# A change to a kernel

A Trainium2 kernel in raw Bass for eight cores. Each change is traced through the code before it is run; then its result is given, and at the end why.

## The inputs

From the reference program:

~~~python
D_MODEL = 1024
BATCH = 8
SEQ = 4096
DEPTH = 1
N_HEADS = 8
HEAD_DIM = 64
D_ATTN = N_HEADS * HEAD_DIM
BLOCK = 256
TOPK = 3
Q_CHUNK = 32
NUM_BUCKETS = 32
MAX_DISTANCE = 128
D_RNN = D_MODEL
RNN_BLOCKS = 16
RNN_BLOCK_DIM = D_RNN // RNN_BLOCKS
CONV_WIDTH = 4
LRU_C = 8.0
D_FF = 4 * D_MODEL
EPS = 1e-6
IN_SPLITS = (D_ATTN, D_ATTN, D_ATTN, D_RNN, D_RNN, D_MODEL, D_MODEL)
D_IN = sum(IN_SPLITS)
kernel_name = "hybrid_moba_rglru_gated_block"
def setup_inputs(seed: int = 0) -> dict:
    key = jax.random.key(seed)
    ks = jax.random.split(key, 20)
    L, D = DEPTH, D_MODEL
    nrm = lambda k, shape, s: jax.random.normal(k, shape, jnp.float32) * s
    u = jax.random.uniform(ks[13], (L, D_RNN), jnp.float32, minval=0.9, maxval=0.999)
    sa = u ** (1.0 / LRU_C)
    lam = jnp.log(sa) - jnp.log1p(-sa)
    return {
        "x": nrm(ks[0], (BATCH, SEQ, D), 1.0),
        "norm1_w": 1.0 + nrm(ks[1], (L, D), 0.02),
        "w_in": nrm(ks[2], (L, D, D_IN), D ** -0.5),
        "b_gate": nrm(ks[3], (L, 2, D), 0.1),
        "q_norm_w": 1.0 + nrm(ks[4], (L, HEAD_DIM), 0.02),
        "k_norm_w": 1.0 + nrm(ks[5], (L, HEAD_DIM), 0.02),
        "rel_bias": nrm(ks[6], (NUM_BUCKETS, N_HEADS), 0.2),
        "conv_w": nrm(ks[7], (L, CONV_WIDTH, D_RNN), CONV_WIDTH ** -0.5),
        "conv_b": nrm(ks[8], (L, D_RNN), 0.02),
        "w_rg_a": nrm(ks[9], (L, RNN_BLOCKS, RNN_BLOCK_DIM, RNN_BLOCK_DIM), RNN_BLOCK_DIM ** -0.5),
        "b_rg_a": nrm(ks[10], (L, D_RNN), 0.1),
        "w_rg_i": nrm(ks[11], (L, RNN_BLOCKS, RNN_BLOCK_DIM, RNN_BLOCK_DIM), RNN_BLOCK_DIM ** -0.5),
        "b_rg_i": nrm(ks[12], (L, D_RNN), 0.1),
        "lru_lambda": lam,
        "w_proj_attn": nrm(ks[14], (L, D_ATTN, D), D_ATTN ** -0.5),
        "w_proj_rnn": nrm(ks[15], (L, D_RNN, D), D_RNN ** -0.5),
        "w_out": nrm(ks[16], (L, D, D), D ** -0.5),
        "norm2_w": 1.0 + nrm(ks[17], (L, D), 0.02),
        "w_ff1": nrm(ks[18], (L, D, D_FF), D ** -0.5),
        "w_ff2": nrm(ks[19], (L, D_FF, D), D_FF ** -0.5),
    }
~~~

## The kernel

This version passes the check below. Parts that the changes do not touch are left out, as marked.

~~~python
import os
import math
import contextlib
import numpy as np
import ml_dtypes
import concourse.bass as bass
import concourse.mybir as mybir
from concourse.bass_utils import run_bass_kernel_spmd
F32 = mybir.dt.float32
BF16 = mybir.dt.bfloat16
AF = mybir.ActivationFunctionType
ALU = mybir.AluOpType
AX = mybir.AxisListType
S, D, NH, DH = 4096, 1024, 8, 64
DIN, DFF = 5632, 4096
NT, CH, NCH, TPC = 32, 512, 8, 4
NB = 16
EPS = 1e-6
NEG = -30000.0
NCORES = 8
class Prog:
    ENGS = ('sync', 'scalar', 'vector', 'gpsimd', 'tensor')
    LAT = 200.0
    def __init__(self):
        self.ops = []
        self.barriers = []
        self.nowaw = set()
        self.fam = []
        self.dbg = None
        self.alias = {}
        self.run = {}
        self.bind = {}
        self.pool = (5, 6, 7)
    def add(self, eng, fn, reads=(), writes=(), dsem=None, cost=100.0, nbytes=0, nowaw=False, fam=None):
        self.ops.append((eng, fn, tuple(reads), tuple(writes), dsem, float(cost), nbytes))
        self.fam.append(fam)
        if nowaw:
            self.nowaw.add(len(self.ops) - 1)
        return len(self.ops) - 1
    def barrier(self):
        self.barriers.append(len(self.ops))
# ... lines 42 to 79 left out
    def _schedule(self, deps, window):
# ... lines 81 to 89 left out
        LAT = self.LAT
# ... lines 91 to 216 left out
    def emit(self, nc, final_wait_keys=(), window=256):
# ... lines 218 to 239 left out
        def skip(j, i):
            return (ops[j][0] == 'tensor' and ops[i][0] == 'tensor'
                    and ops[j][4] is None and ops[i][4] is None)
# ... lines 243 to 272 left out
        for sname in sem_names:
            sems[sname] = stack.enter_context(nc.semaphore(sname.replace(':', '_')))
# ... lines 275 to 305 left out
                def _(e):
                    run_engine('sync', e)
                @block.scalar
                def _(e):
                    run_engine('scalar', e)
                @block.vector
                def _(e):
                    run_engine('vector', e)
                @block.gpsimd
                def _(e):
                    run_engine('gpsimd', e)
                @block.tensor
                def _(e):
                    run_engine('tensor', e)
class Late:
    def __init__(self, gid, fn):
        self.gid = gid
        self.fn = fn
        self.rep = fn(5)
        self.shape = self.rep.shape
        self.dtype = self.rep.dtype
    def __getitem__(self, k):
        return Late(self.gid, lambda b: self.fn(b)[k])
    def rearrange(self, pat, **kw):
        return Late(self.gid, lambda b: self.fn(b).rearrange(pat, **kw))
class Banks:
    def __init__(self, aps):
        self.aps = aps
    def __getitem__(self, i):
        return self.aps[i] if i < 1000 else Late(i, lambda b: self.aps[b])
class Arena:
    def __init__(self, t, nbytes):
        self.t = t
        self.cap = nbytes
        self.off = 0
    def mark(self):
        return self.off
    def reset(self, m):
        self.off = m
    def at(self, off, free_shape, dtype):
        keep, self.off = self.off, off
        v = self.alloc(free_shape, dtype)
        self.off = keep
        return v
    def alloc(self, free_shape, dtype):
        esz = 4 if dtype == F32 else 2
        nel = 1
        for s_ in free_shape:
            nel *= s_
        nbytes = nel * esz
        off = (self.off + 63) // 64 * 64
        assert off + nbytes <= self.cap, ("arena overflow", off, nbytes, self.cap)
        self.off = off + nbytes
        v = self.t[:, off // 2:(off + nbytes) // 2]
        if dtype == F32:
            v = v.bitcast(F32)
        if len(free_shape) == 2:
            v = v.rearrange("p (a b) -> p a b", a=free_shape[0], b=free_shape[1])
        elif len(free_shape) == 3:
            v = v.rearrange("p (a b c) -> p a b c", a=free_shape[0], b=free_shape[1], c=free_shape[2])
        return v
def _t5_bucket(n):
    n = np.maximum(n, 0)
    nf = np.maximum(n, 1).astype(np.float32)
    large = 16 + (np.log(nf / np.float32(16)) / np.float32(math.log(8.0)) * np.float32(16)).astype(np.int32)
    large = np.minimum(large, 31)
    return np.where(n < 16, n, large)
def _host_consts():
# ... lines 374 to 376 left out
    G = np.zeros((33, 384), np.float32)
# ... lines 378 to 386 left out
    E = np.zeros((NH, 16, S), np.float32)
# ... lines 388 to 401 left out
def build_nc(debug=False, phases=(1, 2, 3)):
    nc = bass.Bass("TRN2", target_bir_lowering=False)
    dt_in = lambda name, shape, dt=F32: nc.dram_tensor(name, list(shape), dt, kind="ExternalInput").ap()
# ... lines 405 to 415 left out
    wrga_d = dt_in("w_rg_a", [16, 64, 64])
    wrgi_d = dt_in("w_rg_i", [16, 64, 64])
    cid_d = dt_in("c_identb", [128, 128], BF16)
    cJ_d = dt_in("c_J", [128, 128], BF16)
    cG_d = dt_in("c_G", [33, 384])
    cE_d = dt_in("c_E", [NH, 16, S], BF16)
    cm_d = dt_in("c_mtab", [128, 512], BF16)
    out_d = nc.dram_tensor("out", [NCH, 8, 128, CH], F32, kind="ExternalOutput").ap()
    dram = lambda name, shape, dt=BF16: nc.dram_tensor(name, list(shape), dt, kind="Internal").ap()
    scr_w = dram("scr_w", [NH, 384])
    scr_k = dram("scr_k", [NH, 80, S])
# ... lines 427 to 437 left out
    P = Prog()
    ARENA_BYTES = 212480
    st = contextlib.ExitStack()
    with st:
        arena_t = st.enter_context(nc.sbuf_tensor("arena", [128, ARENA_BYTES // 2], BF16))
        AR = Arena(arena_t, ARENA_BYTES)
        psum_t = st.enter_context(nc.psum_tensor("bank", [128, 4096], F32))
        bankf = [psum_t[:, i * 512:(i + 1) * 512] for i in range(8)]
        bankb = Banks([b.bitcast(BF16) for b in bankf])
        bankf = Banks(bankf)
        def _fsize(ap):
            n_ = 1
            for d_ in ap.shape[1:]:
                n_ *= d_
            return n_
        def op(eng, meth, reads, writes, cost=None, **kw):
            if cost is None:
                if eng == 'tensor':
                    nmov = _fsize(kw['rhs']) if 'rhs' in kw else 128
                    cost = max(nmov, 128) / 2.4 + 6.0
                    if 'rhs' in kw and kw['rhs'].dtype == F32:
                        cost *= 5
                else:
                    ref_ap = kw.get('out', kw.get('ap', kw.get('in_')))
                    nel = _fsize(ref_ap)
                    if eng == 'scalar':
                        cost = nel * 0.8333 + (98.0 if ref_ap.dtype == BF16 else 170.0)
                        for o_ in ('scale', 'bias'):
                            if o_ in kw and not isinstance(kw[o_], float):
                                cost += 89.0
                    elif eng == 'vector':
                        f_ = 1.04
                        if meth in ('tensor_tensor', 'scalar_tensor_tensor', 'tensor_reduce'):
                            f_ = 1.08
                            if meth == 'tensor_reduce':
                                nel = _fsize(kw['in_'])
                        elif meth == 'tensor_tensor_scan':
                            f_ = 2.2
                        elif kw.get('in_', kw.get('in0', ref_ap)).dtype == BF16 and ref_ap.dtype == BF16:
                            f_ = 0.52
                        cost = nel * f_ + 145.0
                    else:
                        f_ = 2.3 if meth == 'tensor_tensor' else 1.0
                        cost = nel * f_ + 150.0
            fam = None
            if eng == 'scalar' and 'func' in kw:
                fam = {AF.Exp: 'exp', AF.Tanh: 'tanh', AF.Ln: 'ln', AF.Sqrt: 'sqrt'}.get(kw['func'])
            late = [k_ for k_ in kw if isinstance(kw[k_], Late)]
            def go(e):
                a_ = dict(kw)
                for k_ in late:
                    a_[k_] = kw[k_].fn(P.bind[kw[k_].gid])
                return getattr(e, meth)(**a_)
            return P.add(eng, go, reads, writes, cost=cost, fam=fam)
        def dma(q, out, in_, dsem, reads, writes, nowaw=False, run=2048, **kw):
            esz = 4 if in_.dtype == F32 else 2
            nb = esz * in_.shape[0] * _fsize(in_)
            i = P.add(q, lambda e, kw=kw: e.dma_start(out=out, in_=in_, **kw), reads, writes, dsem=dsem,
                      cost=(1200.0 if q == 'gpsimd' else 400.0), nbytes=nb, nowaw=nowaw)
            P.run[i] = run
            return i
        K = 1024
# ... lines 500 to 509 left out
        qkcol = AR.alloc([2], F32)
        qkw = AR.alloc([1], F32)
        ssqk = AR.alloc([2, 16], F32)
        kmsum = AR.alloc([4, 2], F32)
        kmT = AR.alloc([4, 32], BF16)
        gm = AR.alloc([NH, 16], F32)
        top8 = AR.alloc([NH, 8], F32)
        maskb = AR.alloc([NH, 16], BF16)
        wbda = AR.alloc([8, 128], BF16)
        wbdi = AR.alloc([8, 128], BF16)
        sq = AR.alloc([1024], F32)
        nsq = [sq[:, 0:512], sq[:, 512:1024]]
        nacc = [AR.alloc([CH], F32) for _ in range(2)]
        nrs = nacc[0]
        qk = [AR.alloc([512], BF16) for _ in range(2)]
        kst = AR.alloc([4, CH], BF16)
        qst = AR.alloc([4, CH], BF16)
        maskT = AR.alloc([CH], BF16)
        vst = AR.alloc([NH, TPC, 128], BF16)
        NPT = 4
        PT = [AR.alloc([1024], BF16) for _ in range(NPT)]
        NG = 6
        kg = [AR.alloc([1024], BF16) for _ in range(NG)]
        vg = [AR.alloc([1024], BF16) for _ in range(NG)]
        qb = [AR.alloc([CH], BF16) for _ in range(2)]
        oT = [AR.alloc([CH], BF16) for _ in range(2)]
        rden = AR.alloc([CH], F32)
        BT = AR.alloc([NH, 256], BF16)
        hT = AR.alloc([8, CH], BF16)
        r0 = (AR.off + 63) // 64 * 64
        AR.reset(r0)
        NR = 2
        xr, cv, cvb, rr, ii, aa, gq = [], [], [], [], [], [], []
        for _ in range(NR):
            xr.append(AR.alloc([CH + 3], F32))
            cv.append(AR.alloc([CH], F32))
            cvb.append(AR.alloc([CH], BF16))
            rr.append(AR.alloc([CH], F32))
# ... lines 548 to 551 left out
        oaT = AR.alloc([4, CH], BF16)
        t1 = AR.alloc([CH], F32)
        t2 = AR.alloc([CH], F32)
        mT = AR.alloc([8, CH], BF16)
        xres = nsq
        r1 = AR.off
        u0 = (AR.off + 63) // 64 * 64
        AR.reset(u0)
        uT = AR.alloc([32, CH], BF16)
        x1T = AR.at(u0, [8, CH], F32)
        xT = AR.at(u0 + 16 * K, [8, CH], F32)
        hX = AR.at(u0, [8, CH], BF16)
        NWS = 5
        ws = [AR.alloc([4096], BF16) for _ in range(NWS)]
        build_nc.sbuf = (AR.off, ARENA_BYTES)
        xk = lambda m: ['uT%d' % (16 + 2 * m), 'uT%d' % (17 + 2 * m)]
        x1k = lambda m: ['uT%d' % (2 * m), 'uT%d' % (2 * m + 1)]
        hTk = ['hT%d' % i for i in range(8)]
        mTk = ['mT%d' % i for i in range(8)]
        wfree = list(range(NWS))
        wused = {}
        def take(nm, img, n_):
            if nm in wused:
                return wused[nm]
            i = wfree.pop(0)
            wused[nm] = i
            dma('sync', ws[i][:, 0:n_], img, 'ld_ws%d' % i, ['im_' + nm], ['ws%d' % i])
            return i
        def done(nm):
            wfree.append(wused.pop(nm))
        AR.reset(r0)
        stg = [AR.alloc([4096], F32) for _ in range(3)]
        assert AR.off <= r1, (AR.off, r1)
        AR.reset(u0)
        tabx = AR.alloc([NH], F32)
        Gs = AR.alloc([384], F32)
        Js = AR.alloc([128], BF16)
        wrow = AR.alloc([384], BF16)
        hk = AR.alloc([8, 256], BF16)
        for i in range(16):
            P.alias['uT%d' % i] = ['tabx', 'Gs', 'Js', 'wrow', 'hk']
        stk = ['stg%d_%d' % (j, pc) for j in range(3) for pc in range(4)]
        for i in range(NR):
            for nm in ('xr', 'xrh', 'cv', 'cvb', 'rr', 'ii', 'aa', 'gq'):
                P.alias['%s%d' % (nm, i)] = stk
        for nm in ['ornT%d' % i for i in range(8)] + mTk + ['oaT', 't1', 't2']:
            P.alias[nm] = stk
        def xslot(c):
            return (x1T, x1k, 'y') if c == 1 else (xT, xk, 'x')
        def hslot(c):
            return {1: (mT, 'mT'), 2: (hX, 'uT')}.get(c, (hT, 'hT'))
        def load_xT(c, parts=1):
            xt, xkk, nm = xslot(c)
            for pc in range(parts):
                w_ = 8 // parts
                keys = [k_ for m in range(pc * w_, (pc + 1) * w_) for k_ in xkk(m)]
                dma('sync', xt[:, pc * w_:(pc + 1) * w_, :], xT_d[c][:, pc * w_:(pc + 1) * w_, :], nm + 'T%d' % pc, [], keys)
        def load_stage(j):
            for pc in range(4):
                dma('sync', stg[j][:, pc * 1024:(pc + 1) * 1024], wqkv_d[j][:, pc * 1024:(pc + 1) * 1024], 'stg%d_%d' % (j, pc), [], ['stg%d_%d' % (j, pc)])
        def conv_stage(j):
            i = wfree.pop(0)
            wused['qkv%d' % j] = i
            for pc in range(4):
                ce = ('scalar', 'vector')[pc % 2]
                op(ce, 'copy' if ce == 'scalar' else 'tensor_copy', ['stg%d_%d' % (j, pc)], ['ws%d' % i], out=ws[i][:, pc * 1024:(pc + 1) * 1024],
                   in_=stg[j][:, pc * 1024:(pc + 1) * 1024])
        def keep_stage(j):
            i = wused['qkv%d' % j]
            dma('sync', img_qkv[j], ws[i], 'iq%d' % j, ['ws%d' % i], ['im_qkv%d' % j])
        op('vector', 'memset', [], ['tabx'], ap=tabx[32:33, :], constant=NEG)
        op('vector', 'memset', [], ['onesf'], ap=onesf, constant=1.0)
        load_xT(0, 4)
        dma('gpsimd', nwc, nw_d, 'c0b', [], ['nwc'])
        dma('gpsimd', tabx[0:32, :], relb_d, 'c1a', ['tabx'], ['tabx'])
        dma('gpsimd', Gs[0:33, :], cG_d, 'c1b', [], ['Gs'])
        dma('gpsimd', Js, cJ_d, 'c1c', [], ['Js'])
        dma('sync', identb, cid_d, 'c0a', [], ['identb'])
        for j in range(3):
            load_stage(j)
        dma('gpsimd', qkcol, qk_d, 'c0e', [], ['qkcol'])
        dma('gpsimd', mtab, cm_d.rearrange("p (a b c) -> p a b c", a=2, b=16, c=16), 'c0d', [], ['mtab'])
        dma('gpsimd', scr_k[:, 64:80, :], cE_d, 'c4', [], ['kE'])
        dma('gpsimd', pvec, pvec_d.rearrange("p (t j) -> p t j", t=8, j=11), 'c0c', [], ['pvec'])
        op('tensor', 'matmul', ['tabx', 'Gs'], ['B7'], out=bankf[7][0:8, 0:384], lhsT=tabx[0:33, :], rhs=Gs[0:33, :], start=True, stop=True)
        op('vector', 'tensor_copy', ['B7'], ['wrow'], out=wrow[0:8, :], in_=bankf[7][0:8, 0:384])
        dma('gpsimd', scr_w, wrow[0:8, :], 'c2', ['wrow'], ['scr_w'])
        dma('gpsimd', hk, bass.AP(scr_w.tensor, 0, [[1, 128], [384, 8], [1, 256]]), 'c3', ['scr_w'], ['hk'])
        op('gpsimd', 'memset', [], ['vst'], ap=vst.rearrange("p a b c -> p (a b c)"), constant=1.0)
        op('vector', 'memset', [], ['kmT'], ap=kmT.rearrange("p a b -> p (a b)"), constant=0.0)
        op('vector', 'memset', [], ['halo'], ap=halo.rearrange("p a b -> p (a b)"), constant=0.0)
        op('vector', 'memset', [], ['hstate'], ap=hstate, constant=0.0)
        op('gpsimd', 'memset', [], ['wbda'], ap=wbda.rearrange("p a b -> p (a b)"), constant=0.0)
        op('gpsimd', 'memset', [], ['wbdi'], ap=wbdi.rearrange("p a b -> p (a b)"), constant=0.0)
        casts = []
        for src, img, nm, n_ in ((wrnn_d, img_rnn, 'rnn', 4), (wgat_d, img_gat, 'gat', 8), (wout_d, img_o, 'o', 2), (w1_d, img_1, 'w1_', 8), (w2_d, img_2, 'w2_', 8)):
            for i in range(n_):
                casts.append((nm + str(i), src[i][:, :, 0:512], img[i].rearrange("p (a b) -> p a b", b=512)))
        def cast_next(mark=None):
            if casts:
                nm, src, img = casts.pop(0)
                dma('gpsimd', img, src, 'im_' + nm, [mark] if mark else [], ['im_' + nm])
        gctr = [0]
        dctr = [999]
        gset = [(0, 1, 2, 3, 4, 5, 6)]
        pvset = [(4, 5)]
        def gb():
            gctr[0] += 1
            if gset[0] is None:
                dctr[0] += 1
                return dctr[0]
            return gset[0][gctr[0] % len(gset[0])]
        def norm_square(m, src, skeys):
            d_, dk = (nacc[m], 'nacc%d' % m) if m < 2 else (nsq[m % 2], 'nsq%d' % (m % 2))
            op('scalar', 'activation', skeys, [dk], out=d_, in_=src, func=AF.Square)
            if m >= 2:
                op('gpsimd' if m % 2 else 'vector', 'tensor_tensor', ['nacc%d' % (m % 2), dk], ['nacc%d' % (m % 2)], out=nacc[m % 2], in0=nacc[m % 2], in1=d_, op=ALU.add)
        def norm_stat():
            bk = gb()
            op('vector', 'tensor_tensor', ['nacc0', 'nacc1'], ['nacc0'], out=nacc[0], in0=nacc[0], in1=nacc[1], op=ALU.add)
            op('tensor', 'matmul', ['nacc0', 'onesf'], ['B%d' % bk], out=bankf[bk], lhsT=onesf, rhs=nacc[0], start=True, stop=True)
            op('scalar', 'activation', ['B%d' % bk], ['nacc0'], out=nrs, in_=bankf[bk], func=AF.Ln, scale=1.0 / D, bias=EPS)
            op('scalar', 'activation', ['nacc0'], ['nacc0'], out=nrs, in_=nrs, func=AF.Exp, scale=-0.5)
        def norm_apply(m, src, skeys, wcol, dst, dkey):
            op('vector', 'scalar_tensor_tensor', skeys + ['nacc0', 'nwc'], [dkey], out=dst, in0=src, scalar=nwc[:, wcol:wcol + 1], in1=nrs, op0=ALU.mult, op1=ALU.mult)
        def FE_norm(c, first=False):
            L = []
            if not first:
                L.append((0.1, lambda: load_xT(c)))
            for m in range(8):
                L.append((0.1, lambda m=m: norm_square(m, xslot(c)[0][:, m, :], xslot(c)[1](m))))
            L.append((2.5, norm_stat))
            return L
        def FE_apply(c):
            xt, xkk, _ = xslot(c)
            ht, hk_ = hslot(c)
            for m in range(8):
                norm_apply(m, xt[:, m, :], xkk(m), m, ht[:, m, :], hk_ + '%d' % m)
            if c:
                dma('sync', scr_h[c], ht.rearrange("p a b -> p (a b)"), 'sh' + hk_, [hk_ + '%d' % m for m in range(8)], ['scr_h%d' % c])
        fctr = [0]
        def fproj(c, tl, nm):
            ht, hk_ = hslot(c)
            bk = gb()
            w_ = wused[nm]
            for dt_ in range(8):
                op('tensor', 'matmul', [hk_ + '%d' % dt_, 'ws%d' % w_], ['B%d' % bk], out=bankf[bk], lhsT=ht[:, dt_, tl * 128:(tl + 1) * 128],
                   rhs=ws[w_][:, dt_ * 512:(dt_ + 1) * 512], start=(dt_ == 0), stop=(dt_ == 7))
            return bk
        def fnormT(bk):
            i = fctr[0] % 2
            fctr[0] += 1
            sk, qk_k, ss = 'nsq%d' % i, 'qk%d' % i, 'ss%d' % i
            op('scalar', 'activation', ['B%d' % bk], [sk], out=nsq[i], in_=bankf[bk], func=AF.Square)
            op('vector', 'tensor_reduce', [sk], [ss], out=ssqk[:, i, 0:8], in_=nsq[i].rearrange("p (a b) -> p a b", a=8, b=64), axis=AX.X, op=ALU.add)
            op('scalar', 'activation', [ss], [ss], out=ssqk[:, i, 8:16], in_=ssqk[:, i, 0:8], func=AF.Ln, scale=1.0 / DH, bias=EPS)
            op('scalar', 'activation', [ss], [ss], out=ssqk[:, i, 0:8], in_=ssqk[:, i, 8:16], func=AF.Exp, scale=-0.5)
            op('vector', 'tensor_tensor', ['B%d' % bk, ss], [qk_k], out=qk[i].rearrange("p (a b) -> p a b", a=8, b=64),
               in0=bankf[bk].rearrange("p (a b) -> p a b", a=8, b=64), in1=ssqk[:, i, 0:8].unsqueeze(2).to_broadcast([128, 8, 64]), op=ALU.mult)
            bt = gb()
            for pr in range(4):
                op('tensor', 'transpose', [qk_k, 'identb'], ['B%d' % bt], out=bankb[bt][:, pr * 128:(pr + 1) * 128], in_=qk[i][:, pr * 128:(pr + 1) * 128], identity=identb)
            return bt
        def FE_k(c, tl):
            bt = fnormT(fproj(c, tl, 'qkv1'))
            op('vector', 'tensor_scalar', ['B%d' % bt, 'qkw'], ['kst%d' % tl], out=kst[:, :, tl * 128:(tl + 1) * 128],
               in0=bankb[bt][:, 0:512].rearrange("p (a b) -> p a b", a=4, b=128), scalar1=qkw[:, 0:1], scalar2=None, op0=ALU.mult)
            if tl == 3:
                kk = ['kst%d' % i for i in range(4)]
                kd = scr_k.rearrange("(a two) p s -> two p a s", two=2)
                for two in range(2):
                    dma('sync', kd[two][0:64, :, c * CH:(c + 1) * CH], kst[two * 64:two * 64 + 64], 'sk%d' % two, kk, ['dk%d_%d' % (c, two)], run=1024)
                op('vector', 'tensor_reduce', kk, ['kmsum'], out=kmsum, in_=kst.rearrange("p a (b s) -> p a b s", b=2, s=256), axis=AX.X, op=ALU.add)
                for two in range(2):
                    op('vector', 'tensor_scalar', ['kmsum'], ['kmT%d_%d' % (c, two)], out=kmT[two * 64:two * 64 + 64, :, two * 16 + 2 * c:two * 16 + 2 * c + 2],
                       in0=kmsum[two * 64:two * 64 + 64], scalar1=1.0 / 256, scalar2=None, op0=ALU.mult)
        def FE_q(c, tl):
            b = 2 * c + tl // 2
            bt = fnormT(fproj(c, tl, 'qkv0'))
            sl = slice(tl * 128, (tl + 1) * 128)
            op('vector', 'tensor_copy', ['B%d' % bt], ['qst%d' % tl, 'fe%d_%d' % (c, tl)], out=qst[:, :, sl], in_=bankb[bt][:, 0:512].rearrange("p (a b) -> p a b", a=4, b=128))
            if b >= 3:
                bg = gb()
                gk = 'B%d' % bg
                for pr in range(4):
                    op('tensor', 'matmul', ['qst%d' % tl, 'kmT'] + ['kmT%d_%d' % (c_, t_) for c_ in range(NCH) for t_ in range(2)], [gk],
                       out=bankf[bg][:, pr * 32:(pr + 1) * 32], lhsT=qst[:, pr, sl], rhs=kmT[:, pr, :], start=True, stop=True)
                op('vector', 'tensor_tensor', [gk, 'mtab'], ['gm'], out=gm, in0=bankf[bg][:, 0:128].rearrange("p (a b) -> p a b", a=8, b=16),
                   in1=mtab[:, 0, b, :].unsqueeze(1).to_broadcast([128, 8, 16]), op=ALU.add)
                for h in range(NH):
                    op('vector', 'max', ['gm'], ['top8_%d' % h], out=top8[:, h, :], in_=gm[:, h, :])
                op('vector', 'tensor_tensor', ['gm'] + ['top8_%d' % h for h in range(NH)], ['gm'], out=gm, in0=gm,
                   in1=top8[:, :, 2:3].to_broadcast([128, 8, 16]), op=ALU.is_lt)
                op('vector', 'tensor_tensor', ['gm', 'mtab'], ['maskb'], out=maskb, in0=gm,
                   in1=mtab[:, 1, b, :].unsqueeze(1).to_broadcast([128, 8, 16]), op=ALU.mult)
            else:
                op('vector', 'tensor_copy', ['mtab'], ['maskb'], out=maskb, in_=mtab[:, 0, b, :].unsqueeze(1).to_broadcast([128, 8, 16]))
            bg = gb()
            op('tensor', 'transpose', ['maskb', 'identb'], ['B%d' % bg], out=bankb[bg][:, 0:128], in_=maskb.rearrange("p a b -> p (a b)"), identity=identb)
            op('vector', 'tensor_copy', ['B%d' % bg], ['mst%d' % tl], out=maskT[:, sl], in_=bankb[bg][:, 0:128])
            if tl == 3:
                qd = scr_q[c].rearrange("(a two) p s -> two p a s", two=2)
                for two in range(2):
                    dma('sync', qd[two][0:64], qst[two * 64:two * 64 + 64], 'sq%d' % two, ['qst%d' % i for i in range(4)], ['dq%d_%d' % (c, two)], run=1024)
                for h in range(NH):
                    dma('sync', scr_q[c][h][64:80], maskT[h * 16:(h + 1) * 16, :], 'sm%d' % h, ['mst%d' % i for i in range(4)], ['dm%d_%d' % (c, h)], run=1024)
        def FE_v(c, tl):
            bk = fproj(c, tl, 'qkv2')
            op('vector' if tl % 2 else 'scalar', 'tensor_copy' if tl % 2 else 'copy', ['B%d' % bk], ['vst%d' % tl, 'vst'] if False else ['vst%d' % tl], out=vst[:, :, tl, 0:64],
               in_=bankf[bk].rearrange("p (a b) -> p a b", a=8, b=64))
            if tl == 3:
                dma('sync', scr_v.rearrange("h p s -> p h s")[:, :, c * CH:(c + 1) * CH], vst.rearrange("p a b c -> p a (b c)"), 'sv',
                    ['vst'] + ['vst%d' % i for i in range(4)], ['dv%d' % c], run=1024)
        def FE_list(c):
            def go(j, tl):
                take('qkv%d' % j, img_qkv[j], 4096)
                (FE_q, FE_k, FE_v)[j](c, tl)
                if tl == 3 and c >= 2:
                    done('qkv%d' % j)
            return [((2.7, 2.4, 1.8)[j], lambda j=j, tl=tl: go(j, tl)) for j in (1, 0, 2) for tl in range(TPC)]
        sctr = [0]
        pctr = [0]
        uctr = [0]
        pend = []
        def scores(u):
# ... lines 777 to 785 left out
            seen = set()
            for (t, i_, col, q0, bias) in g:
                n = CH - q0
                bk = pr[i_]
                fst = i_ not in seen
                seen.add(i_)
                op('tensor', 'matmul', ['kg%d' % sl[t // 8], 'qb%d' % qs], ['B%d' % bk], out=bankf[bk][:, col:col + n],
                   lhsT=kg[sl[t // 8]][0:80, (t % 8) * 128:(t % 8 + 1) * 128], rhs=qb[qs][0:80, q0:CH], start=fst, stop=(bias is None), skip_group_check=True)
                if bias is not None:
                    bc, bw, b0 = bias
                    op('tensor', 'matmul', ['BT', 'identb'], ['B%d' % bk], out=bankf[bk][:, bc:bc + bw], lhsT=identb,
                       rhs=BT[:, h, b0:b0 + bw], start=False, stop=True, skip_group_check=True)
                used = max(used, i_ * 512 + col + n)
            op('scalar', 'activation', ['B%d' % pr[i_] for i_ in sorted(seen)], [ptk], out=pt[:, 0:used],
               in_=psum_t[:, pr[0] * 512:pr[0] * 512 + used], func=AF.Exp)
        def values(u):
# ... lines 802 to 804 left out
            pt, ptk = u['pt'], u['ptk']
            for mi, (t, i_, col, q0, bias) in enumerate(g):
                n = CH - q0
                op('tensor', 'matmul', [ptk, 'vg%d' % sl[t // 8]], [obk], out=bankf[ob][:, q0:CH], lhsT=vg[sl[t // 8]][:, (t % 8) * 128:(t % 8 + 1) * 128],
# ... lines 809 to 836 left out
        def flush():
            while pend:
                values(pend.pop(0))
        def ATT(c, h):
# ... lines 841 to 850 left out
            L = []
# ... lines 852 to 859 left out
        def ATTs(c, h0, h1):
            return [x_ for h in range(h0, h1) for x_ in ATT(c, h)]
# ... lines 862 to 888 left out
        def rnnB(c, ct):
            r_ = ct % NR
            sfx = '%d' % r_
            for (wb, wk, dst, dk, hb_) in ((wbda, 'wbda', rr[r_], 'rr' + sfx, 0), (wbdi, 'wbdi', ii[r_], 'ii' + sfx, 1)):
                bg = gb()
                op('tensor', 'matmul', ['cvb' + sfx, wk, wk + 'x'], ['B%d' % bg], out=bankf[bg], lhsT=wb[:, ct, :], rhs=cvb[r_], start=True, stop=True)
                op('scalar', 'activation', ['B%d' % bg, 'hbias'], [dk], out=dst, in_=bankf[bg], func=AF.Tanh, scale=0.5, bias=hbias[:, ct, hb_:hb_ + 1])
            op('scalar', 'activation', ['rr' + sfx, 'nsp'], ['aa' + sfx], out=aa[r_], in_=rr[r_], func=AF.Exp, scale=nsp[:, ct, 0:1], bias=nsp[:, ct, 0:1])
            op('scalar', 'activation', ['rr' + sfx, 'nsp'], ['rr' + sfx], out=rr[r_], in_=rr[r_], func=AF.Exp, scale=nsp[:, ct, 1:2], bias=nsp[:, ct, 1:2])
            op('gpsimd', 'tensor_scalar', ['rr' + sfx], ['rr' + sfx], out=rr[r_], in0=rr[r_], scalar1=1.0, scalar2=1.0, op0=ALU.min, op1=ALU.subtract)
        def rnnC(c, ct):
            r_ = ct % NR
            sfx = '%d' % r_
            op('scalar', 'activation', ['rr' + sfx], ['rr' + sfx], out=rr[r_], in_=rr[r_], func=AF.Ln, scale=-0.0625, bias=1e-30)
            op('scalar', 'activation', ['rr' + sfx], ['rr' + sfx], out=rr[r_], in_=rr[r_], func=AF.Exp, scale=0.5)
        def rnnD(c, ct):
            r_ = ct % NR
            sfx = '%d' % r_
            hh_ = xr[r_][:, 0:CH]
            op('vector', 'scalar_tensor_tensor', ['ii' + sfx, 'rr' + sfx], ['ii' + sfx], out=ii[r_], in0=ii[r_], scalar=1.0, in1=rr[r_], op0=ALU.add, op1=ALU.mult)
            op('vector', 'tensor_tensor', ['ii' + sfx, 'cv' + sfx], ['cv' + sfx], out=cv[r_], in0=ii[r_], in1=cv[r_], op=ALU.mult)
            op('vector', 'tensor_tensor_scan', ['aa' + sfx, 'cv' + sfx, 'hstate'], ['xr' + sfx, 'xrh' + sfx], out=hh_, data0=aa[r_], data1=cv[r_],
               initial=hstate[:, ct:ct + 1], op0=ALU.mult, op1=ALU.add)
            op('vector', 'tensor_copy', ['xr' + sfx], ['hstate'], out=hstate[:, ct:ct + 1], in_=xr[r_][:, CH - 1:CH])
            op('gpsimd', 'tensor_tensor', ['xr' + sfx, 'xrh' + sfx, 'gq' + sfx], ['ornT%d' % ct], out=ornT[:, ct, :], in0=hh_,
               in1=gq[r_], op=ALU.mult)
        def RNN(c):
            L = [] if c == 0 else [(0.1, lambda: dma('sync', hT.rearrange("p a b -> p (a b)"), scr_h[c], 'lh', ['scr_h%d' % c], hTk))]
# ... lines 917 to 919 left out
                def s0(p2=p2, a=a, wt=wt):
                    wt.append(take('rnn%d' % p2, img_rnn[p2], 4096))
                    rnnA(c, a, wt[0])
                def s1(p2=p2, b=b, wt=wt):
                    rnnA(c, b, wt[0])
                    done('rnn%d' % p2)
# ... lines 926 to 928 left out
        def gating(c, m):
            wt = take('gat%d' % m, img_gat[m], 28 * 128)
            wk = 'ws%d' % wt
            wv = lambda i: ws[wt][:, i * 128:(i + 1) * 128]
            def proj(i0, n_, rhs, keys):
                bk = gb()
                for kt in range(n_):
                    op('tensor', 'matmul', keys(kt) + [wk], ['B%d' % bk], out=bankf[bk], lhsT=wv(i0 + kt), rhs=rhs[:, kt, :], start=(kt == 0), stop=(kt == n_ - 1))
                return bk
            b1 = proj(0, 8, hT, lambda kt: ['hT%d' % kt])
            op('scalar', 'activation', ['B%d' % b1, 'hbias'], ['t1'], out=t1, in_=bankf[b1], func=AF.Tanh, scale=0.5, bias=hbias[:, m, 2:3])
            b3 = proj(16, 4, oaT, lambda kt: ['oaT'])
            op('vector', 'scalar_tensor_tensor', ['t1', 'B%d' % b3], ['t1'], out=t1, in0=t1, scalar=1.0, in1=bankf[b3], op0=ALU.add, op1=ALU.mult)
            b2 = proj(8, 8, hT, lambda kt: ['hT%d' % kt])
            op('scalar', 'activation', ['B%d' % b2, 'hbias'], ['t2'], out=t2, in_=bankf[b2], func=AF.Tanh, scale=0.5, bias=hbias[:, m, 3:4])
            b4 = proj(20, 8, ornT, lambda kt: ['ornT%d' % kt])
            op('vector', 'scalar_tensor_tensor', ['t2', 'B%d' % b4], ['t2'], out=t2, in0=t2, scalar=1.0, in1=bankf[b4], op0=ALU.add, op1=ALU.mult)
            op('gpsimd', 'tensor_tensor', ['t1', 't2'], ['mT%d' % m], out=mT[:, m, :], in0=t1, in1=t2, op=ALU.add)
            done('gat%d' % m)
        xctr = [0]
        def outproj(c, m):
            wt = take('o%d' % (m // 4), img_o[m // 4], 4096)
            bk = gb()
            for kt in range(8):
                i_ = (m % 4) * 8 + kt
                op('tensor', 'matmul', ['mT%d' % kt, 'ws%d' % wt], ['B%d' % bk], out=bankf[bk], lhsT=ws[wt][:, i_ * 128:(i_ + 1) * 128], rhs=mT[:, kt, :],
                   start=(kt == 0), stop=(kt == 7))
            op('vector', 'scalar_tensor_tensor', ['B%d' % bk] + x1k(m), x1k(m), out=x1T[:, m, :], in0=bankf[bk], scalar=0.5, in1=x1T[:, m, :],
               op0=ALU.mult, op1=ALU.add)
            dma('sync', scr_x[c][m], x1T[:, m, :], 'sx%d' % m, x1k(m), ['dx%d_%d' % (c, m)])
            norm_square(m, x1T[:, m, :], x1k(m))
            if m % 4 == 3:
                done('o%d' % (m // 4))
        def FEC_apply():
            for m in range(8):
                norm_apply(m, x1T[:, m, :], x1k(m), 8 + m, mT[:, m, :], 'mT%d' % m)
        def mlp1(c, f):
            wt = take('w1_%d' % (f // 4), img_1[f // 4], 4096)
            bk = gb()
            for dt_ in range(8):
                i_ = dt_ * 512 + (f % 4) * 128
                op('tensor', 'matmul', ['mT%d' % dt_, 'ws%d' % wt], ['B%d' % bk], out=bankf[bk], lhsT=ws[wt][:, i_:i_ + 128], rhs=mT[:, dt_, :],
                   start=(dt_ == 0), stop=(dt_ == 7))
            rl, rk = ((t1, 't1'), (t2, 't2'))[f % 2]
            op('scalar', 'activation', ['B%d' % bk], [rk], out=rl, in_=bankf[bk], func=AF.Relu)
            op('gpsimd' if f % 3 == 2 else 'vector', 'tensor_tensor', [rk], ['uT%d' % f], out=uT[:, f, :], in0=rl, in1=rl, op=ALU.mult)
            if f % 4 == 3:
                done('w1_%d' % (f // 4))
        def mlp2(c, m):
            wt = take('w2_%d' % m, img_2[m], 4096)
            sl = xctr[0] % 2
            xctr[0] += 1
            dma('sync', xres[sl], scr_x[c][m], 'lx%d' % sl, ['dx%d_%d' % (c, m)], ['nsq%d' % sl])
            bk = gb()
            for f in range(32):
                op('tensor', 'matmul', ['uT%d' % f, 'ws%d' % wt], ['B%d' % bk], out=bankf[bk], lhsT=ws[wt][:, f * 128:(f + 1) * 128], rhs=uT[:, f, :],
                   start=(f == 0), stop=(f == 31))
            op('vector', 'tensor_tensor', ['B%d' % bk, 'nsq%d' % sl], ['nsq%d' % sl], out=xres[sl], in0=bankf[bk], in1=xres[sl], op=ALU.add)
            dma('sync', out_d[c][m], xres[sl], 'so_%d' % sl, ['nsq%d' % sl], ['out%d_%d' % (c, m)])
            done('w2_%d' % m)
        W2F = 0.35
        def run(*lists):
            lists = [l for l in lists if l]
            tot = [sum(x_[0] for x_ in l) for l in lists]
            acc = [0.0] * len(lists)
            pos = [0] * len(lists)
            while True:
                live = [i for i in range(len(lists)) if pos[i] < len(lists[i])]
                if not live:
                    break
                i = min(live, key=lambda i: (acc[i] + 0.5 * lists[i][pos[i]][0]) / tot[i])
                w_, fn = lists[i][pos[i]]
                fn()
                acc[i] += w_
                pos[i] += 1
        op('vector', 'scalar_tensor_tensor', ['qkcol'], ['qkw'], out=qkw, in0=qkcol[:, 0:1], scalar=DH ** -0.5,
           in1=qkcol[:, 1:2], op0=ALU.mult, op1=ALU.mult)
        run(FE_norm(0, True))
        FE_apply(0)
        for j in range(3):
            conv_stage(j)
        for g in range(4):
            bk = gb()
            op('tensor', 'matmul', ['hk', 'Js'], ['B%d' % bk], out=bankf[bk], lhsT=Js, rhs=hk[:, 2 * g:2 * g + 2, :],
               start=True, stop=True)
            op('vector', 'tensor_copy', ['B%d' % bk], ['BT'], out=BT[:, 2 * g:2 * g + 2, :],
               in_=bankf[bk].rearrange("p (a b) -> p a b", a=2, b=256))
        gset[0] = (0, 1, 2, 3, 4, 5, 6)
        nx = FE_norm(1) + [(0.5, lambda: FE_apply(1))]
        L = FE_list(0)
        for i_ in range(12):
            L[i_][1]()
            if nx:
                nx.pop(0)[1]()
            if 4 <= i_ < 8:
                cast_next('fe0_%d' % (i_ - 4))
        while nx:
            nx.pop(0)[1]()
        op('scalar', 'activation', ['pvec'], ['tmp8'], out=tmp8, in_=pvec[:, :, 7], func=AF.Exp, scale=-1.0)
        op('scalar', 'activation', ['tmp8'], ['tmp8'], out=tmp8, in_=tmp8, func=AF.Ln, bias=1.0)
        op('vector', 'tensor_scalar', ['tmp8'], ['nsp'], out=nsp[:, :, 0], in0=tmp8, scalar1=-4.0, scalar2=None, op0=ALU.mult)
        op('vector', 'tensor_scalar', ['tmp8'], ['nsp'], out=nsp[:, :, 1], in0=tmp8, scalar1=-8.0, scalar2=None, op0=ALU.mult)
        for jj, src in enumerate((5, 6, 8, 9)):
            op('vector', 'tensor_scalar', ['pvec'], ['hbias'], out=hbias[:, :, jj], in0=pvec[:, :, src], scalar1=0.5, scalar2=None, op0=ALU.mult)
        for wsrc, wdst, nm in ((wrga_d, wbda, 'wbda'), (wrgi_d, wbdi, 'wbdi')):
            v = wsrc.rearrange("(t two) d e -> two d t e", two=2)
            dma('gpsimd', wdst[0:64, :, 0:64], v[0], nm, [nm], [nm])
            dma('gpsimd', wdst[64:128, :, 64:128], v[1], nm + 'x', [nm], [nm + 'x'])
        gset[0] = (6, 7, 2, 3)
        al = []
        for h in range(NH):
            al += ATT(0, h)
            if h:
                al.append((0.01, lambda h=h: cast_next('att0_%d' % (h - 1))))
        run(al, FE_norm(2) + [(0.5, lambda: FE_apply(2))] + FE_list(1) + [(0.1, lambda: [keep_stage(j) for j in range(3)])], RNN(0))
        flush()
        cast_next('att0_7')
        gset[0] = None
        pvset[0] = (4,)
# ... lines 1048 to 1050 left out
        def att_upto(frac):
            nonlocal spent
            L = []
            while units and spent + 0.5 * wts[0] <= frac * 280.0:
                c, h = units.pop(0)
                spent += wts.pop(0)
                L += ATT(c, h)
            return L
        for j in range(NCH):
            cn = j + 3
            L = [(0.1, lambda: dma('sync', oaT.rearrange("p a b -> p (a b)"), scr_o[j], 'loa', ['scr_o%d_%d' % (j, i) for i in range(4)], ['oaT']))]
            fn_ = FE_norm(cn) if cn < NCH else []
            G = []
            for m in range(8):
                G.append((6.1, lambda m=m: gating(j, m)))
                if j == 0:
                    G.append((0.01, lambda m=m: (cast_next('mT%d' % m), cast_next('mT%d' % m))))
                G += fn_[2 * m:2 * m + 2] if m < 7 else fn_[14:]
            if j == 0:
                run(L + G, FE_list(2), att_upto(0.25 / 7.0))
                L = []
            else:
                L += G
            if cn < NCH:
                L.append((0.5, lambda: FE_apply(cn)))
            L.append((0.1, lambda: dma('sync', x1T, xT_d[j], 'lx1%d' % (j % 2), [], [k_ for m in range(8) for k_ in x1k(m)])))
# ... lines 1077 to 1084 left out
            M = [(1.75, lambda f=f: mlp1(j, f)) for f in range(32)] + [(7.0, lambda m=m: mlp2(j, m)) for m in range(8)]
            if j == 0:
                while casts:
                    cast_next()
            run(att_upto((j + 1) / 7.0), M, side)
            if not units:
                flush()
        assert not casts
        P.emit(nc, final_wait_keys=['out%d_%d' % (c, m) for c in range(NCH) for m in range(8)])
        if P.dbg is not None:
            for kk, v in sorted(P.dbg.items(), key=lambda t: -t[1])[:40]:
# ... lines 1096 to 1098 left out
def _prep_inputs(inputs):
# ... lines 1100 to 1115 left out
    shared["qk_col"] = f(np.tile(np.stack([f(inputs["q_norm_w"][0]), f(inputs["k_norm_w"][0])], axis=1), (2, 1)))
# ... lines 1117 to 1125 left out
    for nm in ("w_rnn", "w_gat", "w_o", "w_1", "w_2"):
# ... lines 1127 to 1130 left out
def kernel(**inputs):
    x = np.asarray(inputs["x"], dtype=np.float32)
    shared = _prep_inputs(inputs)
    nc = build_nc()
    in_maps = []
    for i in range(NCORES):
        m = dict(shared)
        m["xT"] = np.ascontiguousarray(x[i].reshape(NCH, CH, 8, 128).transpose(0, 3, 2, 1))
        in_maps.append(m)
    res = run_bass_kernel_spmd(nc, in_maps, core_ids=list(range(NCORES)))
    outs = [np.asarray(r["out"], dtype=np.float32).transpose(0, 3, 1, 2).reshape(S, D) for r in res.results]
    return np.stack(outs, axis=0)
~~~

## The check

Each version is built for the chip and then run in the instruction-level simulator with its race detector on. The run must end, and the outputs must be finite and agree with the reference within bounds. A version can fail by a data race, a semaphore race, a deadlock, NaN or inf, wrong values, a read of memory that it has not written, or a refusal by the build. The simulator fills memory that was never written with NaN and refuses most reads of bytes that still belong to an earlier tile.

## Change 1, to the kernel above

~~~diff
--- before.py
+++ after.py
@@ -527,7 +527,9 @@
         maskT = AR.alloc([CH], BF16)
         vst = AR.alloc([NH, TPC, 128], BF16)
         NPT = 4
+        pt0 = (AR.off + 63) // 64 * 64
         PT = [AR.alloc([1024], BF16) for _ in range(NPT)]
+        hk = AR.at(pt0, [8, 256], BF16)
         NG = 6
         kg = [AR.alloc([1024], BF16) for _ in range(NG)]
         vg = [AR.alloc([1024], BF16) for _ in range(NG)]
@@ -535,6 +537,7 @@
         oT = [AR.alloc([CH], BF16) for _ in range(2)]
         rden = AR.alloc([CH], F32)
         BT = AR.alloc([NH, 256], BF16)
+        Js = AR.at(pt0 + 4096, [128], BF16)
         hT = AR.alloc([8, CH], BF16)
         r0 = (AR.off + 63) // 64 * 64
         AR.reset(r0)
@@ -585,11 +588,9 @@
         AR.reset(u0)
         tabx = AR.alloc([NH], F32)
         Gs = AR.alloc([384], F32)
-        Js = AR.alloc([128], BF16)
         wrow = AR.alloc([384], BF16)
-        hk = AR.alloc([8, 256], BF16)
         for i in range(16):
-            P.alias['uT%d' % i] = ['tabx', 'Gs', 'Js', 'wrow', 'hk']
+            P.alias['uT%d' % i] = ['tabx', 'Gs', 'wrow']
         stk = ['stg%d_%d' % (j, pc) for j in range(3) for pc in range(4)]
         for i in range(NR):
             for nm in ('xr', 'xrh', 'cv', 'cvb', 'rr', 'ii', 'aa', 'gq'):
@@ -625,24 +626,27 @@
         dma('gpsimd', nwc, nw_d, 'c0b', [], ['nwc'])
         dma('gpsimd', tabx[0:32, :], relb_d, 'c1a', ['tabx'], ['tabx'])
         dma('gpsimd', Gs[0:33, :], cG_d, 'c1b', [], ['Gs'])
-        dma('gpsimd', Js, cJ_d, 'c1c', [], ['Js'])
+        dma('gpsimd', Js, cJ_d, 'c1c', [], ['PT2'])
         dma('sync', identb, cid_d, 'c0a', [], ['identb'])
         for j in range(3):
             load_stage(j)
         dma('gpsimd', qkcol, qk_d, 'c0e', [], ['qkcol'])
         dma('gpsimd', mtab, cm_d.rearrange("p (a b c) -> p a b c", a=2, b=16, c=16), 'c0d', [], ['mtab'])
-        dma('gpsimd', scr_k[:, 64:80, :], cE_d, 'c4', [], ['kE'])
         dma('gpsimd', pvec, pvec_d.rearrange("p (t j) -> p t j", t=8, j=11), 'c0c', [], ['pvec'])
         op('tensor', 'matmul', ['tabx', 'Gs'], ['B7'], out=bankf[7][0:8, 0:384], lhsT=tabx[0:33, :], rhs=Gs[0:33, :], start=True, stop=True)
         op('vector', 'tensor_copy', ['B7'], ['wrow'], out=wrow[0:8, :], in_=bankf[7][0:8, 0:384])
-        dma('gpsimd', scr_w, wrow[0:8, :], 'c2', ['wrow'], ['scr_w'])
-        dma('gpsimd', hk, bass.AP(scr_w.tensor, 0, [[1, 128], [384, 8], [1, 256]]), 'c3', ['scr_w'], ['hk'])
+        op('gpsimd', 'memset', [], ['wbda'], ap=wbda.rearrange("p a b -> p (a b)"), constant=0.0)
+        op('gpsimd', 'memset', [], ['wbdi'], ap=wbdi.rearrange("p a b -> p (a b)"), constant=0.0)
         op('gpsimd', 'memset', [], ['vst'], ap=vst.rearrange("p a b c -> p (a b c)"), constant=1.0)
         op('vector', 'memset', [], ['kmT'], ap=kmT.rearrange("p a b -> p (a b)"), constant=0.0)
         op('vector', 'memset', [], ['halo'], ap=halo.rearrange("p a b -> p (a b)"), constant=0.0)
         op('vector', 'memset', [], ['hstate'], ap=hstate, constant=0.0)
-        op('gpsimd', 'memset', [], ['wbda'], ap=wbda.rearrange("p a b -> p (a b)"), constant=0.0)
-        op('gpsimd', 'memset', [], ['wbdi'], ap=wbdi.rearrange("p a b -> p (a b)"), constant=0.0)
+        for wsrc, wdst, nm in ((wrga_d, wbda, 'wbda'), (wrgi_d, wbdi, 'wbdi')):
+            v = wsrc.rearrange("(t two) d e -> two d t e", two=2)
+            dma('gpsimd', wdst[0:64, :, 0:64], v[0], nm, [nm], [nm])
+            dma('gpsimd', wdst[64:128, :, 64:128], v[1], nm + 'x', [nm], [nm + 'x'])
+        dma('gpsimd', scr_w, wrow[0:8, :], 'c2', ['wrow'], ['scr_w'])
+        dma('gpsimd', scr_k[:, 64:80, :], cE_d, 'c4', ['wrow'], ['kE'])
         casts = []
         for src, img, nm, n_ in ((wrnn_d, img_rnn, 'rnn', 4), (wgat_d, img_gat, 'gat', 8), (wout_d, img_o, 'o', 2), (w1_d, img_1, 'w1_', 8), (w2_d, img_2, 'w2_', 8)):
             for i in range(n_):
@@ -661,11 +665,11 @@
                 dctr[0] += 1
                 return dctr[0]
             return gset[0][gctr[0] % len(gset[0])]
-        def norm_square(m, src, skeys):
+        def norm_square(m, src, skeys, alone=False):
             d_, dk = (nacc[m], 'nacc%d' % m) if m < 2 else (nsq[m % 2], 'nsq%d' % (m % 2))
             op('scalar', 'activation', skeys, [dk], out=d_, in_=src, func=AF.Square)
             if m >= 2:
-                op('gpsimd' if m % 2 else 'vector', 'tensor_tensor', ['nacc%d' % (m % 2), dk], ['nacc%d' % (m % 2)], out=nacc[m % 2], in0=nacc[m % 2], in1=d_, op=ALU.add)
+                op('gpsimd' if m % 2 and not alone else 'vector', 'tensor_tensor', ['nacc%d' % (m % 2), dk], ['nacc%d' % (m % 2)], out=nacc[m % 2], in0=nacc[m % 2], in1=d_, op=ALU.add)
         def norm_stat():
             bk = gb()
             op('vector', 'tensor_tensor', ['nacc0', 'nacc1'], ['nacc0'], out=nacc[0], in0=nacc[0], in1=nacc[1], op=ALU.add)
@@ -679,7 +683,7 @@
             if not first:
                 L.append((0.1, lambda: load_xT(c)))
             for m in range(8):
-                L.append((0.1, lambda m=m: norm_square(m, xslot(c)[0][:, m, :], xslot(c)[1](m))))
+                L.append((0.1, lambda m=m: norm_square(m, xslot(c)[0][:, m, :], xslot(c)[1](m), c <= 1)))
             L.append((2.5, norm_stat))
             return L
         def FE_apply(c):
@@ -714,7 +718,7 @@
             return bt
         def FE_k(c, tl):
             bt = fnormT(fproj(c, tl, 'qkv1'))
-            op('vector', 'tensor_scalar', ['B%d' % bt, 'qkw'], ['kst%d' % tl], out=kst[:, :, tl * 128:(tl + 1) * 128],
+            op('vector', 'tensor_scalar', ['B%d' % bt, 'qkw'], ['kst%d' % tl] + (['kf0'] if c + tl == 0 else []), out=kst[:, :, tl * 128:(tl + 1) * 128],
                in0=bankb[bt][:, 0:512].rearrange("p (a b) -> p a b", a=4, b=128), scalar1=qkw[:, 0:1], scalar2=None, op0=ALU.mult)
             if tl == 3:
                 kk = ['kst%d' % i for i in range(4)]
@@ -757,7 +761,7 @@
                     dma('sync', scr_q[c][h][64:80], maskT[h * 16:(h + 1) * 16, :], 'sm%d' % h, ['mst%d' % i for i in range(4)], ['dm%d_%d' % (c, h)], run=1024)
         def FE_v(c, tl):
             bk = fproj(c, tl, 'qkv2')
-            op('vector' if tl % 2 else 'scalar', 'tensor_copy' if tl % 2 else 'copy', ['B%d' % bk], ['vst%d' % tl, 'vst'] if False else ['vst%d' % tl], out=vst[:, :, tl, 0:64],
+            op('vector' if tl % 2 else 'scalar', 'tensor_copy' if tl % 2 else 'copy', ['B%d' % bk, 'vst'], ['vst%d' % tl], out=vst[:, :, tl, 0:64],
                in_=bankf[bk].rearrange("p (a b) -> p a b", a=8, b=64))
             if tl == 3:
                 dma('sync', scr_v.rearrange("h p s -> p h s")[:, :, c * CH:(c + 1) * CH], vst.rearrange("p a b c -> p a (b c)"), 'sv',
@@ -943,7 +947,7 @@
             op('scalar', 'activation', ['B%d' % b2, 'hbias'], ['t2'], out=t2, in_=bankf[b2], func=AF.Tanh, scale=0.5, bias=hbias[:, m, 3:4])
             b4 = proj(20, 8, ornT, lambda kt: ['ornT%d' % kt])
             op('vector', 'scalar_tensor_tensor', ['t2', 'B%d' % b4], ['t2'], out=t2, in0=t2, scalar=1.0, in1=bankf[b4], op0=ALU.add, op1=ALU.mult)
-            op('gpsimd', 'tensor_tensor', ['t1', 't2'], ['mT%d' % m], out=mT[:, m, :], in0=t1, in1=t2, op=ALU.add)
+            op('gpsimd', 'tensor_tensor', ['t1', 't2'], ['mT%d' % m, 'gm%d_%d' % (c, m)], out=mT[:, m, :], in0=t1, in1=t2, op=ALU.add)
             done('gat%d' % m)
         xctr = [0]
         def outproj(c, m):
@@ -1007,12 +1011,13 @@
         FE_apply(0)
         for j in range(3):
             conv_stage(j)
-        for g in range(4):
-            bk = gb()
-            op('tensor', 'matmul', ['hk', 'Js'], ['B%d' % bk], out=bankf[bk], lhsT=Js, rhs=hk[:, 2 * g:2 * g + 2, :],
-               start=True, stop=True)
-            op('vector', 'tensor_copy', ['B%d' % bk], ['BT'], out=BT[:, 2 * g:2 * g + 2, :],
-               in_=bankf[bk].rearrange("p (a b) -> p a b", a=2, b=256))
+        def flip():
+            for g in range(4):
+                bk = gb()
+                op('tensor', 'matmul', ['PT0', 'PT1', 'PT2'], ['B%d' % bk], out=bankf[bk], lhsT=Js, rhs=hk[:, 2 * g:2 * g + 2, :],
+                   start=True, stop=True)
+                op('vector', 'tensor_copy', ['B%d' % bk], ['BT'], out=BT[:, 2 * g:2 * g + 2, :],
+                   in_=bankf[bk].rearrange("p (a b) -> p a b", a=2, b=256))
         gset[0] = (0, 1, 2, 3, 4, 5, 6)
         nx = FE_norm(1) + [(0.5, lambda: FE_apply(1))]
         L = FE_list(0)
@@ -1020,8 +1025,15 @@
             L[i_][1]()
             if nx:
                 nx.pop(0)[1]()
+            if i_ == 1:
+                dma('gpsimd', hk, bass.AP(scr_w.tensor, 0, [[1, 128], [384, 8], [1, 256]]), 'c3', ['scr_w'], ['PT0', 'PT1'])
+                for _ in range(4):
+                    cast_next('kf0')
             if 4 <= i_ < 8:
                 cast_next('fe0_%d' % (i_ - 4))
+                cast_next('fe0_%d' % (i_ - 4))
+            if i_ == 8:
+                flip()
         while nx:
             nx.pop(0)[1]()
         op('scalar', 'activation', ['pvec'], ['tmp8'], out=tmp8, in_=pvec[:, :, 7], func=AF.Exp, scale=-1.0)
@@ -1030,10 +1042,6 @@
         op('vector', 'tensor_scalar', ['tmp8'], ['nsp'], out=nsp[:, :, 1], in0=tmp8, scalar1=-8.0, scalar2=None, op0=ALU.mult)
         for jj, src in enumerate((5, 6, 8, 9)):
             op('vector', 'tensor_scalar', ['pvec'], ['hbias'], out=hbias[:, :, jj], in0=pvec[:, :, src], scalar1=0.5, scalar2=None, op0=ALU.mult)
-        for wsrc, wdst, nm in ((wrga_d, wbda, 'wbda'), (wrgi_d, wbdi, 'wbdi')):
-            v = wsrc.rearrange("(t two) d e -> two d t e", two=2)
-            dma('gpsimd', wdst[0:64, :, 0:64], v[0], nm, [nm], [nm])
-            dma('gpsimd', wdst[64:128, :, 64:128], v[1], nm + 'x', [nm], [nm + 'x'])
         gset[0] = (6, 7, 2, 3)
         al = []
         for h in range(NH):
@@ -1064,7 +1072,7 @@
             for m in range(8):
                 G.append((6.1, lambda m=m: gating(j, m)))
                 if j == 0:
-                    G.append((0.01, lambda m=m: (cast_next('mT%d' % m), cast_next('mT%d' % m))))
+                    G.append((0.01, lambda m=m: (cast_next('gm0_%d' % m), cast_next('gm0_%d' % m))))
                 G += fn_[2 * m:2 * m + 2] if m < 7 else fn_[14:]
             if j == 0:
                 run(L + G, FE_list(2), att_upto(0.25 / 7.0))
~~~

### Trace

1. Inventory in diff order.
- `pt0`, `hk` at `pt0` and `Js` at `pt0 + 4096` move two setup tables from `u0` onto `PT`.
- The `uT` alias list loses `Js` and `hk`.
- The `Js` load writes key `PT2`.
- The `cE_d` load moves down and reads `wrow`. The `wbda`/`wbdi` memsets and loads move up. The `hk` load leaves this spot.
- `norm_square` gets `alone`, true for c <= 1.
- `FE_k` writes an extra key `kf0`.
- `FE_v` reads `vst`.
- `gating` writes `gm%d_%d`.
- The BT matmuls become `flip()`, called at `i_ == 8`. At `i_ == 1` the `hk` load and four casts are issued. Two casts are issued per trip for 4..7.
- The late `wbd` loads are removed, and the gating casts use the mark `gm0_m`.

2. Bytes of the overlay. Each `PT` is 1024 bf16 = 2048 B, a multiple of 64, so PT0 = pt0, PT1 = pt0+2048, PT2 = pt0+4096 and PT3 = pt0+6144. `hk` is 8*256*2 = 4096 B, exactly PT0 and PT1. `Js` is 256 B, at the head of PT2. `at` saves and restores `self.off`, so `kg`, `vg` and everything after `BT` except the setup table `wrow` keep their offsets. Arena growth is zero.

3. Do the keys match the bytes? The `hk` load writes `['PT0', 'PT1']` and the `Js` load writes `['PT2']`. The flip matmul reads all three. The other writer of those bytes is the Exp in `scores`, writing `[ptk]`. The line forming `ptk` is left out, so its spelling cannot be checked. The arrays `kg`, `vg` and `qb` use their own names as keys. If `ptk` is `PT%d`, the first Exp into PT0..PT2 depends on the flip reads. No printed line contradicts that.

4. Bytes left at `u0`. `tabx` is 32 B, `Gs` sits at 64 with 1536 B, and `wrow` follows at 1600 with 768 B. All lie within the first 16 KiB, which `x1T` shares. `load_xT(1)` writes uT0..uT15, each aliased to `['tabx', 'Gs', 'wrow']`. It therefore follows the B7 matmul and the `scr_w` store, both earlier in program order. Is anything else still reading old `Js` or `hk` bytes there? The objects themselves moved, so nothing is. The expansion of aliases sits in left-out lines; these names were used there already.

5. Chain to `BT`. The `tabx` memset and load, then matmul B7 on banks outside `gset` (0..6), then `wrow`, then DMA `c2` with write key `scr_w`, then DMA `c3` reading `scr_w`. The trips run L[0] = FE_k tl 0, L[1] = FE_k tl 1, after which `c3` is issued; `c2` came long before. The furthest element read per row is 127+255 = 382 < 384, so no row is passed. A DMA reading another DMA's output needs the completion semaphore, since the Trainium skill's page on DMA says that one queue does not order them. The key `scr_w` supplies that dependency.

6. `flip` after L[8]. Four times: `gb()`, a matmul of 2*256 = 512 columns, one full bank, with start and stop true, then the copy into `BT` rows 2g, 2g+1. Bank keys `B%d` order it against the projections before and after. `lhsT=Js` is bf16 [128,128] and `rhs=hk` is bf16, both legal as before. `BT` is first read in `scores`, reached only through `ATT(0, h)` later, with key `BT`. Is PT written by attention before the flip? `ATT` is first called after the loop, so program order puts flip first.

7. Gate weights. `wbda` memset (gpsimd, key `wbda`), then load `[0:64, :, 0:64]` with read and write `wbda`, then load `[64:128, :, 64:128]` reading `wbda`, writing `wbdax`. The blocks are disjoint and both follow the memset. `rnnB` reads `wk` and `wk + 'x'`. The fp32 to bf16 casts stay on gpsimd, where the Trainium skill's DMA page allows casting. The removed later copies were the same four DMAs, so each semaphore name is still used once and no wait loses its increment.

8. `kE`. The `c4` load still writes `kE` and now waits for `wrow`. It precedes every `ATT` in program order. Whether the `kg` load reads `kE` is in left-out lines; the key exists for that and has no other printed reader.

9. `FE_v` reading `vst`. The memset fills all of `vst` with 1.0 on gpsimd and is now queued behind two more memsets. Could it land after the V copy? The new read of `vst` makes the copy wait for the memset. The columns 64..127 then stay 1.0, and columns 0..63 are V. The `sv` store reads `vst` and vst0..3.

10. Cast bookkeeping. The list has 4+8+2+8+8 = 30 entries. At `i_ == 1`, 4 (rnn0..3) go out, marked `kf0`. That key is written by `FE_k(0,0)`, since `c + tl == 0` there, already run at trip 0. Trips 4..7 issue 8 (gat0..7) marked `fe0_0..3`, each written by `FE_q(0, tl)` in that same trip. Attention issues 8: o0, o1, w1_0..5. The remaining 10 go out in gating m = 0..4; later calls find `casts` empty and the guard closes them. `assert not casts` holds.

11. Is every image cast before its `take`? rnn0 is cast before `RNN(0)`, gat0..7 before any `gating`, o0/o1 within attention 0, and w1 and w2 before `mlp1`. Every cast moved earlier or kept its place, so the `im_` reads all find a writer. The marks `gm0_m` are written by `gating(0, m)`, executed just before the paired lambda. `gm0_0` does not collide with `gm`.

12. `norm_square` with `alone`. For c 0 and 1, odd m now adds on vector: nacc1 += nsq1, all fp32 SBUF on 128 partitions starting at partition 0, so no different-quadrant inputs. The keys `nacc1` and `dk` are unchanged. `outproj` uses the default. Values are the same sums in the same order.

13. Could the longer gpsimd queue deadlock? Every new dependency points to an earlier `add`, among them those through `wrow`, `kf0`, `fe0_*`, `gm0_*`, `vst` and `PT0` to `PT2`. None of these edges points backward. How `_schedule` orders the queues is left out; queues all taken from one order of the operations that respects the edges cannot form a cycle.

14. `kmT` memset against the `kmT0_0` write: both on vector under different keys, neither altered. The memset has no inputs and stands hundreds of operations ahead in the list. `_schedule` is unseen, so only its early readiness supports its place ahead in Vector's queue; the `kmT0_0` write also waits for `kmsum`, which Vector writes just before it.

15. Weighing. Apart from the `kmT` pair of step 14, no printed line shows a missing edge, a short buffer or an unwritten read. The riskiest new access is the attention Exp into PT0..PT2 against the flip's reads of `hk` and `Js`; it closes through `['PT0', 'PT1', 'PT2']` provided the unseen `ptk` has that spelling. If it did not, these keys would not order that pair. The forecast is that the version passes.

Verdict before the run: it passes the check (chance of passing: 86 in 100).

### Result

The version passed the check.

## Why change 1 passed

A near version failed with a data race:

~~~text
RaceCondition: Single-core race (core 0)
WRITE(arena) without proper synchronization with prior op WRITE(arena) which is Pool instruction #14, but this WRITE is only synchronized with Pool instructions through #4.
Prior Instruction I-12052 :  PL Memset out=[dt.bfloat16@arena_set+13920:[[106240, 128], [1, 4096]]] mode=Const constant=16256  update:S[e_gpsimd]++1
Current Instruction I-2883 : ACT TensorCopy out=[dt.bfloat16@arena_set+13920:[[106240, 128], [512, 8], [1, 64]]] in=[dt.float32@bank_set+512:[[4096, 128], [1, 512]]]  update:S[e_scalar]++1
~~~

From that version to this one:

~~~diff
--- before.py
+++ after.py
@@ -762,5 +762,5 @@
         def FE_v(c, tl):
             bk = fproj(c, tl, 'qkv2')
-            op('vector' if tl % 2 else 'scalar', 'tensor_copy' if tl % 2 else 'copy', ['B%d' % bk], ['vst%d' % tl, 'vst'] if False else ['vst%d' % tl], out=vst[:, :, tl, 0:64],
+            op('vector' if tl % 2 else 'scalar', 'tensor_copy' if tl % 2 else 'copy', ['B%d' % bk, 'vst'], ['vst%d' % tl], out=vst[:, :, tl, 0:64],
                in_=bankf[bk].rearrange("p (a b) -> p a b", a=8, b=64))
             if tl == 3:
~~~

The easiest place to break is the set of ones in `vst`. The Pool memset fills all of `vst`, and `FE_v` then overwrites columns 0 to 63 of each tile. The old copy read only `['B%d' % bk]` and wrote `vst%d`, so no key linked it to the memset.

In the kernel before the change, odd-m adds of `norm_square` ran on Pool. `norm_stat`, and everything fed by it, waited for them, and the memset was listed ahead of them; this likely ordered it indirectly (`_schedule` is not shown). `alone` moves those adds to Vector for `c <= 1`, so that cover goes. The line `['B%d' % bk, 'vst']` replaces it with a direct dependency.

The near version lacks only that read. Its message names the pair. The Pool Memset has 4096 elements, constant 16256 (bf16 1.0), and is Pool instruction #14. The ACT TensorCopy writes `[512, 8], [1, 64]` from the same offset 13920, which is tile 0, and it is synchronized with Pool only through #4. A late memset would replace V by ones.

The rule comes from the code's key tracking and from the message. The architecture page agrees that engines meet only through semaphores. The overlay of `hk` and `Js` on `PT` also ran clean.

On a chip. No chip run of this version is shown, and a pass in the simulator leaves that open.

The trace in hindsight. The forecast was right. Step 9 decided it: the new read of `vst` makes the copy wait. It blamed only the two more memsets ahead of it in the queue. Step 12 closed `alone` with "Values are the same sums in the same order" and never asked what ordering the Pool adds had given.

One step is false. Step 14 says "hundreds of operations ahead in the list"; recounted from the printed code, about 130 operations lie between the `kmT` memset and the first `kmT0_0` write.

Steps 3, 8, 13 and 14 leaned on left-out lines: the spelling of `ptk`, the reader of `kE`, and `_schedule`. The pass settles these for the simulator only.

To carry over. When a change moves work off an engine, check which earlier instructions of that engine were ordered against other engines only through that work, and whether each such pair now has its own key.
